# Opening projection loop of the even layer: order of small-column and index-query matmuls, early weight splits, and the constant loads

A Trainium2 kernel in Tile, reviewed for correctness before it was run.

## The reference

~~~python
import math
import jax
import jax.numpy as jnp
from jax import lax
import numpy as np
D_MODEL = 2048
BATCH = 1
SEQ = 512
DEPTH = 2
EPS = 1e-6
POOL_WINDOWS = (2, 4, 8, 16)
POOL_GROUPS = len(POOL_WINDOWS)
POOL_WIDTH = D_MODEL // 2
POOL_GC = POOL_WIDTH // POOL_GROUPS
DSA_HEADS = 16
DSA_HEAD_DIM = 64
DSA_WIDTH = DSA_HEADS * DSA_HEAD_DIM
IDX_HEADS = 16
IDX_DIM = 64
DSA_MAX_TOPK = 256
Q_BLOCK = 128
SWA_Q_HEADS = 32
SWA_KV_HEADS = 4
SWA_HEAD_DIM = 64
SWA_WIDTH = SWA_Q_HEADS * SWA_HEAD_DIM
WINDOW = 128
NUM_BUCKETS = 32
MAX_DISTANCE = 1024
BIAS_HEADS = 32
EVEN_SPLITS = (POOL_WIDTH, POOL_WIDTH,
               DSA_WIDTH, DSA_HEAD_DIM, DSA_HEAD_DIM,
               DSA_WIDTH,
               IDX_HEADS * IDX_DIM, IDX_DIM, IDX_HEADS)
EVEN_IN = sum(EVEN_SPLITS)
EVEN_OUT_IN = POOL_WIDTH + DSA_WIDTH
ODD_SPLITS = (SWA_WIDTH, SWA_KV_HEADS * SWA_HEAD_DIM, SWA_KV_HEADS * SWA_HEAD_DIM, SWA_WIDTH)
ODD_IN = sum(ODD_SPLITS)
kernel_name = "hybrid_pool_dsa_swa_sink_block"
def rms_norm(x, g):
    xf = x.astype(jnp.float32)
    y = xf * lax.rsqrt(jnp.mean(xf * xf, axis=-1, keepdims=True) + EPS) * g.astype(jnp.float32)
    return y.astype(x.dtype)
def split_cols(h, sizes):
    return jnp.split(h, np.cumsum(sizes)[:-1].tolist(), axis=-1)
def t5_bucket(n):
    n = jnp.maximum(n, 0)
    max_exact = NUM_BUCKETS // 2
    nf = jnp.maximum(n, 1).astype(jnp.float32)
    large = max_exact + (jnp.log(nf / max_exact) / math.log(MAX_DISTANCE / max_exact)
                         * (NUM_BUCKETS - max_exact)).astype(jnp.int32)
    large = jnp.minimum(large, NUM_BUCKETS - 1)
    return jnp.where(n < max_exact, n, large)
def causal_multiscale_pool(a):
    B, T, G, C = a.shape
    cs = jnp.cumsum(a.astype(jnp.float32), axis=1)
    csp = jnp.concatenate([jnp.zeros((B, 1, G, C), jnp.float32), cs], axis=1)
    t = jnp.arange(T)
    outs = []
    for g, w in enumerate(POOL_WINDOWS):
        lo = jnp.maximum(t + 1 - w, 0)
        s = csp[:, t + 1, g] - csp[:, lo, g]
        cnt = (t + 1 - lo).astype(jnp.float32)
        outs.append(s / cnt[None, :, None])
    return jnp.stack(outs, axis=2).astype(a.dtype)
def dsa_attention(q, k, v, iq, ik, iw, rel_bias, topk):
    B, T, H, d = q.shape
    nb = T // Q_BLOCK
    scale = DSA_HEAD_DIM ** -0.5
    keys = jnp.arange(T)
    def to_blocks(z):
        return jnp.swapaxes(z.reshape((B, nb, Q_BLOCK) + z.shape[2:]), 0, 1)
    def block_fn(args):
        qb, iqb, iwb, start = args
        pos_q = start + jnp.arange(Q_BLOCK)
        s_idx = jnp.einsum('bqhe,bse->bqhs', iqb, ik).astype(jnp.float32) * (IDX_DIM ** -0.5)
        score = jnp.einsum('bqhs,bqh->bqs', jax.nn.relu(s_idx), iwb.astype(jnp.float32))
        score = jnp.where(keys[None, None, :] <= pos_q[None, :, None], score, -jnp.inf)
        _, idx = lax.top_k(score, topk)
        valid = idx <= pos_q[None, :, None]
        kg = jax.vmap(lambda kk, ii: kk[ii])(k, idx)
        vg = jax.vmap(lambda vv, ii: vv[ii])(v, idx)
        logits = jnp.einsum('bqhd,bqkd->bhqk', qb, kg).astype(jnp.float32) * scale
        bias = rel_bias[t5_bucket(pos_q[None, :, None] - idx)][..., :H]
        logits = logits + jnp.transpose(bias, (0, 3, 1, 2)).astype(jnp.float32)
        logits = jnp.where(valid[:, None], logits, -jnp.inf)
        p = jax.nn.softmax(logits, axis=-1).astype(vg.dtype)
        return jnp.einsum('bhqk,bqkd->bqhd', p, vg)
    starts = jnp.arange(nb) * Q_BLOCK
    out = lax.map(block_fn, (to_blocks(q), to_blocks(iq), to_blocks(iw), starts))
    return jnp.swapaxes(out, 0, 1).reshape(B, T, H, d)
def swa_sink_attention(q, k, v, sinks, rel_bias):
    B, T, HQ, d = q.shape
    HKV = k.shape[2]
    G = HQ // HKV
    W = WINDOW
    nb = T // W
    qb = q.reshape(B, nb, W, HKV, G, d)
    def with_prev(z):
        zb = z.reshape(B, nb, W, HKV, d)
        prev = jnp.concatenate([jnp.zeros_like(zb[:, :1]), zb[:, :-1]], axis=1)
        return jnp.concatenate([prev, zb], axis=2)
    kw, vw = with_prev(k), with_prev(v)
    logits = jnp.einsum('bnqhgd,bnkhd->bnhgqk', qb, kw).astype(jnp.float32) * (d ** -0.5)
    i = jnp.arange(W)
    j = jnp.arange(2 * W)
    dist = W + i[:, None] - j[None, :]
    bias = rel_bias[t5_bucket(dist)][..., :HQ]
    bias = jnp.transpose(bias, (2, 0, 1)).reshape(HKV, G, W, 2 * W).astype(jnp.float32)
    in_window = (dist >= 0) & (dist < W)
    has_prev = (jnp.arange(nb)[:, None, None] > 0) | (j[None, None, :] >= W)
    mask = in_window[None] & has_prev
    logits = jnp.where(mask[None, :, None, None], logits + bias, -jnp.inf)
    sink = jnp.broadcast_to(sinks.astype(jnp.float32).reshape(HKV, G)[None, None, :, :, None, None],
                            (B, nb, HKV, G, W, 1))
    p = jax.nn.softmax(jnp.concatenate([logits, sink], axis=-1), axis=-1)[..., :-1]
    out = jnp.einsum('bnhgqk,bnkhd->bnqhgd', p.astype(vw.dtype), vw)
    return out.reshape(B, T, HQ * d)
def even_layer(x, norm_g, w_in, pool_w, pool_scale, q_gain, k_gain, w_out, rel_bias):
    B, T, _ = x.shape
    h = rms_norm(x, norm_g) @ w_in
    p_in, p_gate, dq, dk, dv, d_gate, iq, ik, iw = split_cols(h, EVEN_SPLITS)
    pa = p_in.reshape(B, T, POOL_GROUPS, POOL_GC)
    pooled = causal_multiscale_pool(pa) - pa
    py = jnp.einsum('btgc,gcd->btgd', pooled, pool_w) * pool_scale.reshape(POOL_GROUPS, POOL_GC)
    py = jax.nn.silu(p_gate) * py.reshape(B, T, POOL_WIDTH)
    q = rms_norm(dq.reshape(B, T, DSA_HEADS, DSA_HEAD_DIM), q_gain)
    k = rms_norm(dk, k_gain)
    iq = iq.reshape(B, T, IDX_HEADS, IDX_DIM)
    iw = iw * (IDX_HEADS ** -0.5)
    topk = min(DSA_MAX_TOPK, T // 4)
    o = dsa_attention(q, k, dv, iq, ik, iw, rel_bias, topk)
    dy = jax.nn.silu(d_gate) * o.reshape(B, T, DSA_WIDTH)
    return x + jnp.concatenate([py, dy], axis=-1) @ w_out
def odd_layer(x, norm_g, w_in, q_gain, k_gain, sinks, w_out, rel_bias):
    B, T, _ = x.shape
    h = rms_norm(x, norm_g) @ w_in
    q, k, v, gate = split_cols(h, ODD_SPLITS)
    q = rms_norm(q.reshape(B, T, SWA_Q_HEADS, SWA_HEAD_DIM), q_gain)
    k = rms_norm(k.reshape(B, T, SWA_KV_HEADS, SWA_HEAD_DIM), k_gain)
    v = v.reshape(B, T, SWA_KV_HEADS, SWA_HEAD_DIM)
    o = swa_sink_attention(q, k, v, sinks, rel_bias)
    return x + (jax.nn.silu(gate) * o) @ w_out
def setup_inputs(seed: int = 0) -> dict:
    key = jax.random.key(seed)
    ks = jax.random.split(key, 16)
    n_even = (DEPTH + 1) // 2
    n_odd = DEPTH // 2
    nrm = jax.random.normal
    f32 = jnp.float32
    return {
        "x": nrm(ks[0], (BATCH, SEQ, D_MODEL), f32),
        "rel_bias": 0.5 * nrm(ks[1], (NUM_BUCKETS, BIAS_HEADS), f32),
        "even_norm": 1.0 + 0.02 * nrm(ks[2], (n_even, D_MODEL), f32),
        "even_w_in": nrm(ks[3], (n_even, D_MODEL, EVEN_IN), f32) * D_MODEL ** -0.5,
        "even_pool_w": nrm(ks[4], (n_even, POOL_GROUPS, POOL_GC, POOL_GC), f32) * POOL_GC ** -0.5,
        "even_pool_scale": 1.0 + 0.02 * nrm(ks[5], (n_even, POOL_WIDTH), f32),
        "even_q_gain": 1.0 + 0.02 * nrm(ks[6], (n_even, DSA_HEAD_DIM), f32),
        "even_k_gain": 1.0 + 0.02 * nrm(ks[7], (n_even, DSA_HEAD_DIM), f32),
        "even_w_out": nrm(ks[8], (n_even, EVEN_OUT_IN, D_MODEL), f32) * EVEN_OUT_IN ** -0.5,
        "odd_norm": 1.0 + 0.02 * nrm(ks[9], (n_odd, D_MODEL), f32),
        "odd_w_in": nrm(ks[10], (n_odd, D_MODEL, ODD_IN), f32) * D_MODEL ** -0.5,
        "odd_q_gain": 1.0 + 0.02 * nrm(ks[11], (n_odd, SWA_HEAD_DIM), f32),
        "odd_k_gain": 1.0 + 0.02 * nrm(ks[12], (n_odd, SWA_HEAD_DIM), f32),
        "odd_sinks": nrm(ks[13], (n_odd, SWA_Q_HEADS), f32),
        "odd_w_out": nrm(ks[14], (n_odd, SWA_WIDTH, D_MODEL), f32) * SWA_WIDTH ** -0.5,
    }
def reference(x, rel_bias, even_norm, even_w_in, even_pool_w, even_pool_scale, even_q_gain,
              even_k_gain, even_w_out, odd_norm, odd_w_in, odd_q_gain, odd_k_gain, odd_sinks,
              odd_w_out):
    for layer in range(DEPTH):
        i = layer // 2
        if layer % 2 == 0:
            x = even_layer(x, even_norm[i], even_w_in[i], even_pool_w[i], even_pool_scale[i],
                           even_q_gain[i], even_k_gain[i], even_w_out[i], rel_bias)
        else:
            x = odd_layer(x, odd_norm[i], odd_w_in[i], odd_q_gain[i], odd_k_gain[i],
                          odd_sinks[i], odd_w_out[i], rel_bias)
    return x
_drawn_inputs = setup_inputs
def setup_inputs(seed=0):
    import zlib
    import numpy as np
    out = dict(_drawn_inputs(seed))
    spreads = {}
    factors = {'even_norm': 4.275,
     'even_pool_scale': 7.772,
     'even_q_gain': 8.0,
     'even_k_gain': 8.0,
     'odd_norm': 8.0,
     'odd_q_gain': 8.0,
     'odd_k_gain': 8.0,
     'odd_sinks': 43.528}
    for name, (base, spread) in spreads.items():
        noise = np.random.default_rng([zlib.crc32(name.encode()), seed]).standard_normal(out[name].shape)
        drawn = base * np.exp(spread * noise) if base else spread * noise
        out[name] = jnp.asarray(drawn.astype(out[name].dtype))
    for name, factor in factors.items():
        out[name] = (out[name] * factor).astype(out[name].dtype)
    return out
~~~

## The kernel before

This version passed the check below.

Parts that the change does not touch are left out, as marked.

~~~python
import math
from contextlib import ExitStack
import numpy as np
import concourse.bass as bass
import concourse.tile as tile
from concourse import mybir
from concourse.masks import make_identity
from concourse._compat import with_exitstack
F32 = mybir.dt.float32
F32R = mybir.dt.float32r
BF16 = mybir.dt.bfloat16
AF = mybir.ActivationFunctionType
OP = mybir.AluOpType
AX = mybir.AxisListType
P = 128
T = 512
D = 2048
NK = D // P
NT = T // P
EPS = 1e-6
NEG = -1e30
TAKEN = -3e38
TOPK = 128
POOL_W = (2, 4, 8, 16)
E_IN = 5328
O_IN = 4608
P_IN, P_GATE, DQ, DK, D_GATE, IQ, IK = 0, 1024, 2048, 3072, 3200, 4224, 5248
OQ, OK, OG = 0, 2048, 2560
@with_exitstack
def trunk(ctx, tc, x, rel_bias, even_norm, even_w_in, even_pool_w, even_pool_scale, even_q_gain,
# ... lines 31 to 33 left out
    V, S, G, PE = nc.vector, nc.scalar, nc.gpsimd, nc.tensor
    cst = ctx.enter_context(tc.tile_pool(name="cst", bufs=1))
    sb = ctx.enter_context(tc.tile_pool(name="sb", bufs=2))
    ps = ctx.enter_context(tc.tile_pool(name="ps", bufs=1, space=bass.MemoryType.PSUM))
    dr = ctx.enter_context(tc.tile_pool(name="dr", bufs=1, space=bass.MemoryType.DRAM))
    ctx.enter_context(tc.manual_schedule())
    def bank(tag):
        return ps.tile([P, 512], F32, tag=tag, name=f"ps_{tag}", bufs=2)
    def s2k():
        return sb.tile([P, 512], F32, tag="s2", name="s2", bufs=4)
    def pt():
        return sb.tile([P, 512], F32R, tag="pt", name="pt", bufs=4)
# ... lines 46 to 55 left out
    RAW, HALVES, AHEAD = 3, 6, 4
# ... lines 57 to 61 left out
    def load_to(n):
        while done["load"] < min(n, len(loads)):
            i = done["load"]
            raw = sb.tile([P, 1024], F32, tag="wr", name="wr", bufs=RAW)
            for view, src in loads[i]:
                if src is None:
                    G.memset(view(raw), 0.0)
                else:
                    nc.sync.dma_start(out=view(raw), in_=src)
            raws[i] = raw
            done["load"] += 1
    def split_to(n):
        while done["split"] < min(n, 2 * len(loads)):
# ... lines 75 to 77 left out
            hi = sb.tile([P, 512], F32R, tag="wh", name="wh", bufs=HALVES)
            lo = sb.tile([P, 512], F32R, tag="wl", name="wl", bufs=HALVES)
# ... lines 80 to 90 left out
    def plan_rows(w, ncols, c0, k0):
        return plan([(lambda r: r.rearrange("p (k c) -> p k c", k=2),
                      ap(w, k0 * P * ncols + c0, [[ncols, P], [P * ncols, 2], [1, 512]]))])
    def view(n, k):
        split_to(n + 1)
        flush(("w", n))
        return [t.rearrange("p (k c) -> p k c", k=k) for t in parts[n]]
    def mm3(o, wh, wl, xh, xl, start, stop):
        PE.matmul(o, wh, xh, start=start, stop=False)
        PE.matmul(o, wh, xl, start=False, stop=False)
        PE.matmul(o, wl, xh, start=False, stop=stop)
    queue, deferred = [], []
    count = {"queued": 0, "done": 0}
    def col_job(acts, w, ncols, c0, finish, hook=None, t0=0):
        us = [plan_cols(w, ncols, c0, k0) for k0 in (0, 8)]
        def run():
            acc = bank("acc")
            for k in range(NK):
                u = us[k // 8] + k % 8 // 4
                hi, lo = view(u, 4)
                a = acts[k]
                flush(("split", id(a)))
                mm3(acc[:, :T - t0], hi[:, k % 4, :], lo[:, k % 4, :], a[:, 0, t0:], a[:, 1, t0:], k == 0, k == NK - 1)
                if k % 4 == 0:
                    split_to(u + 1 + AHEAD)
                if hook:
                    hook(k)
                if k == NK - 1:
                    finish(acc)
                yield
        queue.append(run())
        count["queued"] += NK
    def row_job(acts, w, ncols, c0, banks, finish, hook=None):
        us = [plan_rows(w, ncols, c0, k0) for k0 in range(0, NK, 2)]
        def run():
            acc = [bank(t) for t in banks]
            for k in range(NK):
                n = us[k // 2] + k % 2
                u = view(n, 1)
                split_to(n + 1 + AHEAD)
                a = acts[k]
                flush(("split", id(a)))
                for i in range(NT):
                    for n, (xx, ww) in enumerate(((0, 0), (1, 0), (0, 1))):
                        PE.matmul(acc[i], a[:, xx, i * P:(i + 1) * P], u[ww][:, 0, :],
                                  start=(k == 0 and n == 0), stop=(k == NK - 1 and n == 2))
                    if hook and i == 0:
                        hook(k)
                    if k == NK - 1:
                        finish(acc, i)
                    yield
        queue.append(run())
        count["queued"] += NT * NK
    def tick():
        for d in deferred:
            d[0] -= 1
        while deferred and deferred[0][0] <= 0:
            deferred.pop(0)[2]()
    def pump(n):
        while n > 0 and queue:
            if next(queue[0], "end") == "end":
                queue.pop(0)
# ... lines 153 to 158 left out
    def later(n, f, tag=None):
        at = next((i for i, d in enumerate(deferred) if d[0] > n), len(deferred))
        deferred.insert(at, [n, tag, f])
    def flush(tag=None):
        while True:
            at = next((i for i, d in enumerate(deferred) if tag is None or d[1] == tag), None)
            if at is None:
                return
            deferred.pop(at)[2]()
    xs = {}
    for c in range(4):
        for i in range(NT):
            xs[i, c] = sb.tile([P, 512], F32, tag="y", name="xs", bufs=16)
    def load_x(c, c0=0, c1=512):
        for i in range(NT):
            nc.sync.dma_start(out=xs[i, c][:, c0:c1], in_=x2[i * P:(i + 1) * P, c * 512 + c0:c * 512 + c1])
    def small_unit(k0, n=4):
        v4 = lambda r: r.rearrange("p (k c) -> p k c", k=4)
# ... lines 177 to 179 left out
                views.append((lambda r, j=j, a=a, b=b: v4(r)[:, j:j + n, a:b],
                              ap(w_in0, (k0 + j) * P * E_IN + c, [[E_IN, P], [P * E_IN, n], [1, b - a]])))
        return plan(views)
    small_us, iq_us = {}, {}
    small_us[0] = small_unit(0, 2)
    iq_us[0, 0] = plan([(lambda r, j=j: r.rearrange("p (k c) -> p k c", k=8)[:, j:j + 4, :],
                         ap(w_in0, j * P * E_IN + IQ, [[E_IN, P], [P * E_IN, 4], [1, P]])) for j in (0, 4)])
    small_us[1] = small_unit(4)
    small_us[2] = small_unit(8)
    iq_us[0, 1] = plan_cols(w_in0, E_IN, IQ, 8)
    small_us[3] = small_unit(12)
    x_first = {}
    def load_first(k, queue):
        x_first[k] = s2k()
        queue.dma_start(out=x_first[k].rearrange("p (i c) -> p i c", i=NT),
                          in_=ap(x2, k * P, [[D, P], [P * D, NT], [1, P]]))
    vrow = sb.tile([P, 512], F32, tag="gt", name="vrow", bufs=2)[0:40, 0:P]
    nc.scalar.dma_start(out=vrow[0:NK], in_=ap(even_norm, 0, [[P, NK], [1, P]]))
    load_first(0, nc.sync)
    load_first(1, nc.scalar)
    load_to(2)
    load_x(0, 256, 512)
    load_to(3)
    load_x(0, 0, 256)
    load_x(1)
    ident = cst.tile([P, P], F32, name="ident")
    make_identity(nc, ident)
    flip = cst.tile([P, P], F32, name="flip")
    G.memset(flip, 0.0)
    G.affine_select(out=flip, in_=flip, compare_op=OP.not_equal, fill=1.0, base=1 - P, pattern=[[1, P]],
                    channel_multiplier=1)
    vecs = cst.tile([P, 40], F32, name="vecs")
    gain0, gain1, pscale = vecs[:, 0:16], vecs[:, 16:32], vecs[:, 32:40]
    qg0 = cst.tile([P, 1], F32, name="qg0")
    qg1 = cst.tile([P, 1], F32, name="qg1")
    kg0 = cst.tile([P, 64], F32, name="kg0")
    kg1 = cst.tile([P, 64], F32, name="kg1")
    sinks = cst.tile([P, 32], F32, name="sinks")
    relb = cst.tile([33, 32], F32, name="relb")
    for r0, n, src in ((16, NK, odd_norm), (32, 8, even_pool_scale)):
        nc.scalar.dma_start(out=vrow[r0:r0 + n], in_=ap(src, 0, [[P, n], [1, P]]))
    warm = cst.tile([P, 1], F32, name="warm")
    G.memset(warm, 0.0)
    S.activation(warm, warm, AF.Tanh)
    def load_constants():
        for h in range(2):
            nc.sync.dma_start(out=qg0[h * 64:(h + 1) * 64], in_=ap(even_q_gain, 0, [[1, 64], [1, 1]]))
            nc.sync.dma_start(out=qg1[h * 64:(h + 1) * 64], in_=ap(odd_q_gain, 0, [[1, 64], [1, 1]]))
        nc.sync.dma_start(out=kg0, in_=ap(even_k_gain, 0, [[0, P], [1, 64]]))
        nc.sync.dma_start(out=kg1, in_=ap(odd_k_gain, 0, [[0, P], [1, 64]]))
        nc.sync.dma_start(out=sinks, in_=ap(odd_sinks, 0, [[0, P], [1, 32]]))
        nc.sync.dma_start(out=relb[0:32, :], in_=rel_bias)
    mhalf = cst.tile([P, 32], F32, name="mhalf")
    G.memset(mhalf, -0.5)
    halves = cst.tile([P, 2], BF16, name="halves")
    G.memset(halves, 0.0)
    G.memset(halves[0:64, 0:1], 1.0)
    G.memset(halves[64:128, 1:2], 1.0)
    G.memset(relb, 1.0)
    cinv = cst.tile([P, 4, 16], F32, name="cinv")
    cnt = cst.tile([P, 16], F32, name="cnt")
    G.iota(cnt, pattern=[[1, 16]], base=1, channel_multiplier=0, allow_small_or_imprecise_dtypes=True)
    for g, w in enumerate(POOL_W):
        V.tensor_scalar(out=cinv[:, g, :], in0=cnt, scalar1=float(w), scalar2=None, op0=OP.min)
    V.reciprocal(out=cinv, in_=cinv)
    def rsqrt(v, n, name):
        r = cst.tile([P, n], F32, name=name + "r", tag="rs_r", bufs=2)
        u = cst.tile([P, n], F32, name=name + "u", tag="rs_u", bufs=2)
        G.tensor_tensor(out=r, in0=v, in1=mhalf[:, :n], op=OP.pow)
        G.tensor_tensor(out=u, in0=r, in1=v, op=OP.mult)
        G.tensor_tensor(out=u, in0=u, in1=r, op=OP.mult)
        G.tensor_scalar(out=u, in0=u, scalar1=-0.5, scalar2=1.5, op0=OP.mult, op1=OP.add)
        o = cst.tile([P, n], F32, name=name, tag="rs_o", bufs=4)
        G.tensor_tensor(out=o, in0=r, in1=u, op=OP.mult)
        return o
    def head_scale(ss, rstd, rstd2, shape, extra, name):
        n = shape[0] * shape[1]
        v = cst.tile([P, n], F32, name=name + "v", tag="rs_v", bufs=2)
        v3 = v.rearrange("p (a b) -> p a b", a=shape[0])
        V.tensor_tensor(out=v3, in0=ss, in1=rstd2[:, :, None].to_broadcast([P, shape[0], shape[1]]),
                        op=OP.mult)
        G.tensor_scalar(out=v, in0=v, scalar1=1.0 / 64, scalar2=EPS, op0=OP.mult, op1=OP.add)
        r = rsqrt(v, n, name)
        o = cst.tile([P, n], F32, name=name + "o", tag="hs_o", bufs=4)
        o3 = o.rearrange("p (a b) -> p a b", a=shape[0])
        G.tensor_tensor(out=o3, in0=r.rearrange("p (a b) -> p a b", a=shape[0]),
                        in1=rstd[:, :, None].to_broadcast([P, shape[0], shape[1]]), op=OP.mult)
        if extra != 1.0:
            G.tensor_scalar(out=o, in0=o, scalar1=extra, scalar2=None, op0=OP.mult)
        return o3
    def token_scales(ssq, name):
        v = cst.tile([P, NT], F32, name=name + "v")
        V.tensor_scalar(out=v, in0=ssq, scalar1=1.0 / D, scalar2=EPS, op0=OP.mult, op1=OP.add)
        r = rsqrt(v, NT, name)
        rstd = cst.tile([P, NT], F32, name=name + "rstd")
        rstd2 = cst.tile([P, NT], F32, name=name + "rstd2")
        rh = cst.tile([P, NT], F32, name=name + "rh")
# ... lines 277 to 279 left out
        R = cst.tile([P, 512], F32, tag="R", name=name + "R", bufs=1)
        back = [cst.tile([P, NT], F32, name=name + n) for n in ("back", "back2")]
        def spread(tag):
            b = bank(tag)
            for i in range(NT):
                PE.matmul(b[:, i * P:(i + 1) * P], rh[:, i:i + 1].to_broadcast([P, P]), ident,
                          start=True, stop=True)
            S.copy(R, b)
            b = bank(tag)
            PE.matmul(b[:, 0:NT], flip, rstd, start=True, stop=True)
            V.tensor_copy(out=back[0], in_=b[:, 0:NT])
            V.tensor_tensor(out=back[1], in0=back[0], in1=back[0], op=OP.mult)
# ... lines 292 to 296 left out
    def stack(src, t0, n, scale=None, then=None):
        q = sb.tile([P, 2, 512], F32R, tag="qS", name="qS", bufs=3)
        half = [(slice(h * 64, h * 64 + 64), slice(64 - h * 64, 128 - h * 64)) for h in range(2)]
        for h, (a, o) in enumerate(half):
            if scale is None:
                S.copy(rev(q[a, h, :n]), fwd(src[a, t0:t0 + n]))
            else:
                S.activation(rev(q[a, h, :n]), fwd(src[a, t0:t0 + n]), AF.Copy, scale=scale[a, 0:1])
        def low():
            for h, (a, o) in enumerate(half):
                if scale is None:
                    V.tensor_tensor(out=rev(q[o, h, :n]), in0=fwd(src[a, t0:t0 + n]),
# ... lines 309 to 317 left out
    def silu(src, R, then):
        u = s2k()
        t = sb.tile([P, 512], F32, tag="gt", name="gt", bufs=2)
# ... lines 321 to 327 left out
    def y_tile(k):
        y[k] = sb.tile([P, 512], F32, tag="y", name="y", bufs=16)
        return y[k]
    def split_tile(src, name):
        a = sb.tile([P, 2, 512], F32R, tag="h", name=name, bufs=16)
# ... lines 333 to 336 left out
    D_EXP, D_SUM, D_NORM = (4, 5), 8, 11
    W_LG, W_V0, W_V1 = 0.67, 0.1, 0.8
    class Pair:
# ... lines 340 to 343 left out
        def start(self):
            for h in range(2):
                l = self.pool.tile([P, self.off[-1]], F32, tag="L", name="L", bufs=4)
                self.L.append(l)
            self.fill(self.L)
        def logits(self, h, q, rq, grow):
            l = self.L[h]
            nmx = cst.tile([P, NT], F32, tag="nmx", name="nmx", bufs=4)
            ss = cst.tile([P, NT], F32, tag="ss", name="ss", bufs=4)
            rs = cst.tile([P, NT], F32, tag="rs", name="rs", bufs=4)
            es = cst.tile([P, NT], F32, tag="es", name="es", bufs=4)
# ... lines 355 to 362 left out
            for step in self.products:
                s = bank("S")
                for b, dst, n, k0, kn, kt in step:
                    for part in range(2):
                        PE.matmul(s[:, dst:dst + kn], q[:, h, b * P:(b + 1) * P], kt()[:, part, k0:k0 + kn],
                                  start=part == 0, stop=part == 1)
                for b, dst, n, k0, kn, kt in step:
# ... lines 370 to 379 left out
                if self.sink is not None:
                    V.tensor_scalar(out=m, in0=m, scalar1=self.sink(h), scalar2=-1.0, op0=OP.max, op1=OP.mult)
                def exps(b0=b0, b1=b1, last=step is self.products[-1]):
                    for b in range(b0, b1):
                        lb = l[:, self.off[b]:self.off[b + 1]]
                        S.activation(lb, lb, AF.Exp, bias=nmx[:, b:b + 1], scale=1.0, accum_out=ss[:, b:b + 1])
                    if last and self.sink is not None:
                        S.activation(es, nmx, AF.Exp, bias=self.sink(h), scale=1.0)
                later(D_EXP[self.sink is not None], exps, self)
# ... lines 389 to 392 left out
        def values(self):
# ... lines 394 to 397 left out
            for n0 in range(0, len(us), 2):
                grp = us[n0:n0 + 2]
                tb = bank("T")
                for n, u in enumerate(grp):
                    for h in range(2):
                        PE.transpose(tb[:, (2 * n + h) * P:(2 * n + h + 1) * P], self.L[h][:, u[1]:u[1] + P], ident)
                w = 256 * len(grp)
                hi, lo = pt(), pt()
# ... lines 406 to 417 left out
        def products_of(self, n0, grp, hi, lo):
            flush((self, n0))
            for n, u in enumerate(grp):
                half = u[0] // 2
                if half not in self.ob:
                    self.ob[half] = bank("O")
                o = self.ob[half][:, u[0] % 2 * 256:u[0] % 2 * 256 + 256]
                for part in range(2):
                    PE.matmul(o, self.vals(u[2]), (hi, lo)[part][:, n * 256:(n + 1) * 256],
                              start=u[3] and part == 0, stop=u[4] and part == 1)
                if u[4] and u[0] % 2 == 1:
                    self.combine(half)
        def combine(self, half):
            o4 = self.ob[half].rearrange("p (b h q) -> p b h q", b=2, h=2)
            t = sb.tile([P, 2, P], F32, tag="ot", name="ot", bufs=2)
# ... lines 433 to 440 left out
            later(2, adds, (self, "y"))
    def q_job(acts, w, ncols, c0, gain, qs, j, scales):
        def finish(acc):
            q = stack(acc, 0, 512, gain)
# ... lines 445 to 454 left out
            def stats():
                b = bank("T")
                for i in range(NT):
                    for n in range(3):
                        PE.matmul(b[:, 2 * i:2 * i + 2], s3[n][:, i * P:(i + 1) * P], halves,
                                  start=n == 0, stop=n == 2)
                def scale():
# ... lines 462 to 465 left out
            later(16, stats)
        col_job(acts, w, ncols, c0, finish)
    def attend(pairs, qs, grow, pumps, before, after, mid=None):
        n = len(pairs)
        for j in range(n + 1):
# ... lines 471 to 478 left out
            if j:
                vl = pairs[j - 1].values()
            total = max(0, pumps(j) - count["done"])
            nl, nv = 2 * len(pairs[0].products), 2 * -(-len(pairs[0].units) // 2)
            steps = [(W_LG * i / nl, lg) for i in range(nl)] + [(W_V0 + W_V1 * i / nv, vl) for i in range(nv)]
            flush("after")
            spent = 0
            for at, g in sorted(steps, key=lambda t: t[0]):
                pump(int(at * total) - spent)
                spent = max(spent, int(at * total))
                next(g, None)
                if mid and g is lg and at == steps[nl - 1][0]:
                    later(2, lambda j=j: mid(j))
            for g in (lg, vl):
# ... lines 493 to 498 left out
    lay0 = tc.tile_pool(name="lay0", bufs=1)
    l0 = lay0.__enter__()
    kT = l0.tile([P, 2, 512], F32R, name="kT")
    vv = l0.tile([P, NT, P], F32R, name="vv")
    MO = (0, 128, 384, 768, 1280)
    mask = l0.tile([P, 1280], BF16, name="mask")
# ... lines 505 to 507 left out
    mix_scope = tc.tile_pool(name="mix", bufs=1)
    mx = mix_scope.__enter__()
    ikT = mx.tile([P, 2, 512], F32R, name="ikT")
    SO = {1: 0, 2: 256, 3: 640}
    score = mx.tile([P, 1152], F32, name="score")
# ... lines 513 to 517 left out
    x1 = dr.tile([T, D], F32, name="x1")
    acts = {}
    def x_tile(k):
        b = bank("O")
        for i in range(NT):
            src = x_first[k][:, i * P:(i + 1) * P] if k in x_first else xs[i, k // 4][:, k % 4 * P:(k % 4 + 1) * P]
            PE.transpose(b[:, i * P:(i + 1) * P], src, ident)
        a = sb.tile([P, 2, 512], F32R, tag="h", name="h", bufs=16)
        S.activation(a[:, 0, :], b, AF.Copy, scale=gain0[:, k:k + 1])
        V.scalar_tensor_tensor(out=a[:, 1, :], in0=b, scalar=gain0[:, k:k + 1], in1=rd(a[:, 0, :]),
                               op0=OP.mult, op1=OP.subtract)
        acts[k] = a
    rv0 = dr.tile([16, 640], F32, name="rv0")
    rv1 = dr.tile([32, 512], F32, name="rv1")
    def bias_rows(oh, n0, n1, heads, dst):
        n = n1 - n0
        t = sb.tile([P, 512], F32, tag="gt", name="oh", bufs=2)
        nc.sync.dma_start(out=t[0:33, :n], in_=oh[:, n0:n1])
        def product():
            b = bank("O")
            PE.matmul(b[0:heads, :n], relb[:, 0:heads], t[0:33, :n], start=True, stop=True)
            later(1, lambda: keep(b))
        def keep(b):
            S.copy(t[0:heads, :n], b[0:heads, :n])
            nc.sync.dma_start(out=dst[:, n0:n1], in_=t[0:heads, :n])
        later(3, product)
    def bias_tile(pool, rv, ncols, h, n):
        g = pool.tile([P, n], F32, tag="G", name="G", bufs=2)
        nc.sync.dma_start(out=g, in_=ap(rv, h * ncols, [[1, P], [1, n]]))
        return g
    small_ps = [bank("S"), bank("S"), bank("T"), bank("T")]
    iq_ps = [bank("acc")]
    ssq_p = cst.tile([P, NT, 4], F32, name="ssq_p")
    s_half = [small_us[k // 4] + k % 4 // 2 for k in range(NK)]
    q_half = [iq_us[0, k // 8] + k % 8 // 4 for k in range(NK)]
    iq_st = []
    for j in range(1, 8):
        col_job(acts, w_in0, E_IN, IQ + j * P, lambda acc: stack(acc, 0, 384, then=iq_st.append),
                t0=P)
    split_to(1)
    def vectors(r0, r1):
        vb = bank("O")
        PE.transpose(vb[:, 0:r1], vrow[0:r1], ident[0:r1, 0:r1])
        V.tensor_copy(out=vecs[:, r0:r1], in_=vb[:, r0:r1])
    vectors(0, NK)
    x_tile(0)
    flush()
    split_to(max(s_half[0], q_half[0]) + 1)
    flush()
    x_tile(1)
    for k in range(NK):
        sh, sl = view(s_half[k], 2)
        ih, il = view(q_half[k], 4)
        a = acts[k]
        mm3(iq_ps[0][:, :384], ih[:, k % 4, :], il[:, k % 4, :], a[:, 0, P:], a[:, 1, P:], k == 0, k == NK - 1)
        if k + 2 < NK:
            x_tile(k + 2)
        n = min(k + 3, NK - 1)
        split_to(max(s_half[n], q_half[n]) + 1 + k + 3 - n)
        for i in range(NT):
            for n, (xx, ww) in enumerate(((0, sh), (1, sh), (0, sl))):
                PE.matmul(small_ps[i][:, 0:256], a[:, xx, i * P:(i + 1) * P], ww[:, k % 2, :],
                          start=(k == 0 and n == 0), stop=(k == NK - 1 and n == 2))
        tick()
        if k == 1:
            load_x(2)
            vectors(NK, 40)
            V.tensor_scalar(out=pscale, in0=pscale, scalar1=2.0, scalar2=None, op0=OP.mult)
        if k == 3:
            load_x(3)
        if k == 6:
            load_constants()
        if k in (7, 8, 13):
            bias_rows(*{7: (onehot0, 0, 512, 16, rv0), 8: (onehot0, 512, 640, 16, rv0),
                        13: (onehot1, 0, 512, 32, rv1)}[k])
        if 3 <= k < 11:
            for m in (2 * (k - 3), 2 * (k - 3) + 1):
                sq = rd(pt())
                S.activation(sq, xs[m % 4, m // 4], AF.Square, accum_out=ssq_p[:, m % 4, m // 4:m // 4 + 1])
        if k == 11:
            ssq = cst.tile([P, NT], F32, name="ssq")
            V.reduce_sum(out=ssq, in_=ssq_p, axis=AX.X)
            rstd, rstd2, R, spread, back0 = token_scales(ssq, "n0")
    qs0 = {}
    pw = even_pool_w.rearrange("l g c d -> (l g c) d")
    pooled, pws = {}, {}
    def pool_in(g, half):
        def finish(acc):
            a = mx.tile([P, 528], F32, tag="pa", name="pa", bufs=1)
            G.memset(a[:, 0:16], 0.0)
            V.tensor_tensor(out=a[:, 16:528], in0=acc, in1=R, op=OP.mult)
            prev, w = a, 1
            for n in range(g + 1):
                t = mx.tile([P, 528], F32, tag="pss", name="pss", bufs=2)
                lo = 2 * w - 1
                G.tensor_tensor(out=t[:, lo:528], in0=prev[:, lo:528], in1=prev[:, lo - w:528 - w], op=OP.add)
                prev, w = t, 2 * w
            hi, lo = pt(), pt()
            d = s2k()
            def differ():
                G.tensor_tensor(out=d[:, 0:16], in0=prev[:, 16:32], in1=cinv[:, g, :], op=OP.mult)
                G.tensor_tensor(out=d[:, 0:16], in0=d[:, 0:16], in1=a[:, 16:32], op=OP.subtract)
                V.scalar_tensor_tensor(out=d[:, 16:512], in0=prev[:, 32:528], scalar=1.0 / w, in1=a[:, 32:528],
                                       op0=OP.mult, op1=OP.subtract)
            later(2 * g + 4, differ)
            def parted():
                S.copy(hi, d)
                V.tensor_tensor(out=lo, in0=d, in1=rd(hi), op=OP.subtract)
            later(2 * g + 6, parted)
            pooled[g, half] = (hi, lo)
            if half == 0:
                raw = s2k()
                nc.sync.dma_start(out=raw.rearrange("p (k d) -> p k d", k=2),
                                  in_=ap(pw, g * 256 * 256, [[256, P], [P * 256, 2], [1, 256]]))
                ph = mx.tile([P, 512], F32R, tag="ph", name="ph", bufs=1)
                pl = mx.tile([P, 512], F32R, tag="pl", name="pl", bufs=1)
# ... lines 634 to 637 left out
                pws[g] = [t.rearrange("p (k d) -> p k d", k=2) for t in (ph, pl)]
        col_job(acts, w_in0, E_IN, P_IN + (2 * g + half) * P, finish)
    def pool_gate(g, m):
        def finish(acc):
            def mix(gt):
                ph, pl = pws[g]
                b = bank("O")
                for k in range(2):
                    mm3(b, ph[:, k, m * P:(m + 1) * P], pl[:, k, m * P:(m + 1) * P], *pooled[g, k],
                        k == 0, k == 1)
                V.scalar_tensor_tensor(out=y_tile(2 * g + m), in0=b, scalar=pscale[:, 2 * g + m:2 * g + m + 1],
                                       in1=gt, op0=OP.mult, op1=OP.mult)
            silu(acc, R, mix)
        col_job(acts, w_in0, E_IN, P_GATE + (2 * g + m) * P, finish)
    scales = lambda: back0
    for g in range(4):
        pool_in(g, 0)
        pool_in(g, 1)
        if g > 1:
            q_job(acts, w_in0, E_IN, DQ + (g - 2) * P, qg0, qs0, g - 2, scales)
        pool_gate(g, 0)
        pool_gate(g, 1)
    gates, ready = {}, set()
    def gated(j, k, last):
        if j in gates and j in ready:
            ready.discard(j)
            G.tensor_tensor(out=y[k], in0=y[k], in1=gates.pop(j), op=OP.mult)
            if k >= last:
                give(k)
    def gate_job(acts, w, ncols, c0, j, R, hook=None):
        def finish(acc):
            silu(acc, R, lambda t: (gates.__setitem__(j, t), gated(j, 8 + j, 14)))
        col_job(acts, w, ncols, c0, finish, hook)
    ya = {}
    def give(k):
        ya[k] = split_tile(y[k], "yh")
    base0 = count["queued"]
    q_job(acts, w_in0, E_IN, DQ + 2 * P, qg0, qs0, 2, scales)
    for j in range(8):
        if 0 < j < 6:
            q_job(acts, w_in0, E_IN, DQ + (j + 2) * P, qg0, qs0, j + 2, scales)
        gate_job(acts, w_in0, E_IN, D_GATE + j * P, j, R, (lambda k: 11 < k and give(k - 12)) if j == 7 else None)
    x1n = {}
    acts1 = {}
    res = {}
    ssq1_p = cst.tile([P, NT, 4], F32, name="ssq1_p")
    def x1_tile(k):
        b = bank("acc")
        for i in range(NT):
            PE.transpose(b[:, i * P:(i + 1) * P], x1n[i, k // 4][:, k % 4 * P:(k % 4 + 1) * P], ident)
        a = sb.tile([P, 2, 512], F32R, tag="h", name="h1", bufs=16)
        acts1[k] = a
# ... lines 690 to 694 left out
    def out0_job(s, banks):
        def finish(acc, i):
            t = sb.tile([P, 512], F32, tag="y", name="x1n", bufs=16)
            x1n[i, s] = t
            V.tensor_tensor(out=t, in0=acc[i], in1=res[i], op=OP.add)
            nc.sync.dma_start(out=x1[i * P:(i + 1) * P, s * 512:(s + 1) * 512], in_=t)
            later(2, lambda: S.activation(rd(pt()), t, AF.Square, accum_out=ssq1_p[:, i, s:s + 1]))
        def hook(k):
            if s == 0 and k + 4 < 14:
                give(k + 4)
            if s == 3 and 0 < k < 13:
                x1_tile(k - 1)
            if k in (8, 9, 10, 11):
                i = k - 8
                res[i] = s2k()
                nc.sync.dma_start(out=res[i], in_=x2[i * P:(i + 1) * P, s * 512:(s + 1) * 512])
        row_job(ya, w_out0, D, s * 512, banks, finish, hook)
    for s in range(4):
        out0_job(s, ("T", "T", "O", "O") if s % 2 else ("acc", "S", "S", "acc"))
    kv0 = count["queued"]
    row_job(acts1, w_in1, O_IN, OK, ("S", "S", "T", "T"), lambda kv, i: i == NT - 1 and kv_done(kv),
            lambda k: k in (1, 2, 3, 4) and x1_tile(k + 11))
    qs1 = {}
    sc1 = {}
    scales1 = lambda: sc1["back"]
    split_to(done["split"] + 4)
    stack(iq_ps[0], 0, 384, then=iq_st.append)
    ssk = cst.tile([P, NT], F32, name="ssk")
    iwf = mx.tile([P, NT, 16], F32, name="iwf")
    iw = mx.tile([P, NT, 16], F32, name="iw")
    rw = cst.tile([P, NT], F32, name="rw")
    kdt = sb.tile([P, NT, 256], F32, tag="qS", name="kdt", bufs=3)
# ... lines 727 to 731 left out
    for i in range(NT):
        S.activation(sqk[:, i * 64:(i + 1) * 64], small_ps[i][:, 0:64], AF.Square, accum_out=ssk[:, i:i + 1])
    for i in range(NT):
        S.activation(vv[:, i, 0:64], small_ps[i][:, 64:128], AF.Copy, scale=rstd[:, i:i + 1])
    def small_a():
        kst["rk"] = head_scale(ssk[:, :, None], rstd, rstd2, (NT, 1), 1.0, "rk0")
        for i in range(NT):
            p = small_ps[i]
            V.tensor_scalar(out=kd3[i][:, 0, :, :], in0=p[:, None, 128:192].to_broadcast([P, 2, 64]),
                            scalar1=rstd[:, i:i + 1], scalar2=None, op0=OP.mult)
            V.tensor_scalar(out=iwf[:, i, :], in0=p[:, 192:208], scalar1=rstd[:, i:i + 1],
                            scalar2=rw[:, i:i + 1], op0=OP.mult, op1=OP.mult)
    def small_b():
        for i in range(NT):
            p = small_ps[i]
            V.scalar_tensor_tensor(out=vv[:, i, 64:128], in0=p[:, 64:128], scalar=rstd[:, i:i + 1],
                                   in1=rd(vv[:, i, 0:64]), op0=OP.mult, op1=OP.subtract)
    def small_c():
        for i in range(NT):
            for r in range(2):
                V.scalar_tensor_tensor(out=kd3[i][:, 1, r, :], in0=small_ps[i][:, 0:64],
                                       scalar=kst["rk"][:, i, 0:1], in1=kg0, op0=OP.mult, op1=OP.mult)
    later(2, small_a)
    later(4, small_b)
    later(10, small_c)
    def key_pair():
        for n, t in ((0, ikT), (1, kT)):
            b = bank("O")
            for i in range(NT):
                PE.transpose(b[:, i * P:(i + 1) * P], kds[i][:, n * P:(n + 1) * P], ident)
            def parted(b=b, t=t):
                S.copy(t[:, 0, :], b)
                V.tensor_tensor(out=t[:, 1, :], in0=b, in1=rd(t[:, 0, :]), op=OP.subtract)
            later(1, parted)
    def flip_weights():
        b = bank("O")
        PE.matmul(b[:, 0:64], flip, iwf.rearrange("p i h -> p (i h)"), start=True, stop=True)
        later(1, lambda: V.tensor_copy(out=iw.rearrange("p i h -> p (i h)"), in_=b[:, 0:64]))
    pump(6)
# ... lines 771 to 775 left out
    def index_scores(j):
        q = iq_st[j]
        for h in range(2):
            for b in (1, 2, 3):
                n = (b + 1) * P
                s = bank("S")
                for part in range(2):
                    PE.matmul(s[:, :n], q[:, h, (b - 1) * P:b * P], ikT[:, part, :n],
                              start=part == 0, stop=part == 1)
                r = s2k()
# ... lines 786 to 802 left out
    for b in (1, 2, 3):
        c = score[:, SO[b]:SO[b] + (b + 1) * P]
        for _ in range(TOPK // 8):
            m8 = cst.tile([P, 8], F32, tag="m8", name="m8", bufs=2)
            V.max(out=m8, in_=c)
            V.match_replace(out=c, in_to_replace=m8, in_values=c, imm_value=TAKEN)
            pump(3)
# ... lines 810 to 817 left out
    att_scope = tc.tile_pool(name="att0", bufs=1)
# ... lines 819 to 832 left out
    units0 = [(b, MO[b] + c * P, c, c == 0, c == b) for b in range(NT) for c in range(b + 1)]
    prod0 = [[(b, 0, (b + 1) * P, 0, max((b + 1) * P, 256), lambda: kT)] for b in range(NT)]
    pairs = [Pair(at, NT, MO, units0, 0, fill0(j), prod0, lambda c: vv[:, c, :], yk=8 + j) for j in range(8)]
    load_bias0(0)
# ... lines 837 to 850 left out
    lay1 = tc.tile_pool(name="lay1", bufs=1)
    l1 = lay1.__enter__()
    kn = l1.tile([P, NT, 4, 64], F32, name="kn")
    vv1 = l1.tile([P, NT, 4, P], F32R, name="vv1")
    kts = {}
    def kv_done(kv):
        rstd, rstd2 = sc1["rstd"], sc1["rstd2"]
        ssk1 = cst.tile([P, NT, 4], F32, name="ssk1")
# ... lines 859 to 872 left out
    def key_tile(g, tag):
        b = bank(tag)
        for i in range(NT):
            PE.transpose(b[0:64, i * P:(i + 1) * P], kn[:, i, g, :], ident)
        t = l1.tile([P, 2, 512], F32R, tag="kT", name="kT1", bufs=1)
        for h in range(2):
# ... lines 879 to 890 left out
    for j in range(16):
        if 0 < j < 14:
            q_job(acts1, w_in1, O_IN, OQ + (j + 2) * P, qg1, qs1, j + 2, scales1)
        gate1_job(j, (lambda k: 11 < k and give(k - 12)) if j == 15 else None)
    pump_to(kv0 + 3 * NT)
    ssq1 = cst.tile([P, NT], F32, name="ssq1")
# ... lines 897 to 899 left out
    spread("O")
    pump_to(kv0 + NT * NK + 14)
    key_tile(0, "O")
    G1 = {}
    def load_bias1(j):
        for h in range(2):
            G1[j, h] = bias_tile(l1, rv1, 512, 2 * j + h, 384)
    units1 = [(b, b * 256 + c * P, max(b - 1, 0) + c if b else 0, c == 0, c == 1 or b == 0)
              for b in range(NT) for c in range(1 if b == 0 else 2)]
    def prods1(g):
        return [[(b, b % 2 * 256, 256, max(b - 1, 0) * P, 256, lambda: kts[g]) for b in (b0, b0 + 1)]
                for b0 in (0, 2)]
    cur = {}
# ... lines 913 to 927 left out
    def mid1(j):
        if j % 4 == 3 and j < 15:
            key_tile(j // 4 + 1, "S")
    def grow1(h, b, lb):
# ... lines 932 to 935 left out
    def out_job(s, banks):
        def finish(acc, i):
            r = res[i]
            V.tensor_tensor(out=r, in0=acc[i], in1=r, op=OP.add)
            nc.sync.dma_start(out=o2[i * P:(i + 1) * P, s * 512:(s + 1) * 512], in_=r)
        def hook(k):
            if s == 0 and k + 4 < 14:
# ... lines 943 to 956 left out
_INS = ["x", "rel_bias", "even_norm", "even_w_in", "even_pool_w", "even_pool_scale", "even_q_gain",
# ... lines 958 to 973 left out
def kernel(**inputs):
# ... lines 975 to 980 left out
    for name, v in given:
        arrays[f"in_{name}"] = v
        args.append(nc.dram_tensor(f"in_{name}", v.shape, mybir.dt.from_np(v.dtype), kind="ExternalInput").ap())
    args.append(nc.dram_tensor("out_0", (1, T, D), F32, kind="ExternalOutput").ap())
# ... lines 985 to 989 left out
~~~

## The change

The opening loop projects the input, scaled by `gain0` only, onto two sets of columns at once: the narrow columns (key, value, index key, index weights) and the first 128 index-query columns. The new version runs the narrow matmuls of step `k` first and the index-query matmuls of step `k - 1` after them. The tensor engine can then start on the first weight half, while the index-query half gets one more step to arrive and be split. It also builds the second activation tile before the next splits and issues the `relb` load first among the constants, because the bias products are its earliest user.

~~~diff
--- before.py
+++ after.py
@@ -221,15 +221,15 @@
     warm = cst.tile([P, 1], F32, name="warm")
     G.memset(warm, 0.0)
     S.activation(warm, warm, AF.Tanh)
     def load_constants():
+        nc.sync.dma_start(out=relb[0:32, :], in_=rel_bias)
         for h in range(2):
             nc.sync.dma_start(out=qg0[h * 64:(h + 1) * 64], in_=ap(even_q_gain, 0, [[1, 64], [1, 1]]))
             nc.sync.dma_start(out=qg1[h * 64:(h + 1) * 64], in_=ap(odd_q_gain, 0, [[1, 64], [1, 1]]))
         nc.sync.dma_start(out=kg0, in_=ap(even_k_gain, 0, [[0, P], [1, 64]]))
         nc.sync.dma_start(out=kg1, in_=ap(odd_k_gain, 0, [[0, P], [1, 64]]))
         nc.sync.dma_start(out=sinks, in_=ap(odd_sinks, 0, [[0, P], [1, 32]]))
-        nc.sync.dma_start(out=relb[0:32, :], in_=rel_bias)
     mhalf = cst.tile([P, 32], F32, name="mhalf")
     G.memset(mhalf, -0.5)
     halves = cst.tile([P, 2], BF16, name="halves")
     G.memset(halves, 0.0)
@@ -561,24 +561,27 @@
         V.tensor_copy(out=vecs[:, r0:r1], in_=vb[:, r0:r1])
     vectors(0, NK)
     x_tile(0)
     flush()
-    split_to(max(s_half[0], q_half[0]) + 1)
+    x_tile(1)
+    split_to(q_half[0] + 1)
     flush()
-    x_tile(1)
-    for k in range(NK):
-        sh, sl = view(s_half[k], 2)
-        ih, il = view(q_half[k], 4)
-        a = acts[k]
-        mm3(iq_ps[0][:, :384], ih[:, k % 4, :], il[:, k % 4, :], a[:, 0, P:], a[:, 1, P:], k == 0, k == NK - 1)
+    for k in range(NK + 1):
+        if k < NK:
+            sh, sl = view(s_half[k], 2)
+            a = acts[k]
+            for n, (xx, ww) in enumerate(((0, sh), (1, sh), (0, sl))):
+                for i in range(NT):
+                    PE.matmul(small_ps[i][:, 0:256], a[:, xx, i * P:(i + 1) * P], ww[:, k % 2, :],
+                              start=(k == 0 and n == 0), stop=(k == NK - 1 and n == 2))
+        if k:
+            ih, il = view(q_half[k - 1], 4)
+            mm3(iq_ps[0][:, :384], ih[:, (k - 1) % 4, :], il[:, (k - 1) % 4, :], acts[k - 1][:, 0, P:],
+                acts[k - 1][:, 1, P:], k == 1, k == NK)
         if k + 2 < NK:
             x_tile(k + 2)
         n = min(k + 3, NK - 1)
-        split_to(max(s_half[n], q_half[n]) + 1 + k + 3 - n)
-        for i in range(NT):
-            for n, (xx, ww) in enumerate(((0, sh), (1, sh), (0, sl))):
-                PE.matmul(small_ps[i][:, 0:256], a[:, xx, i * P:(i + 1) * P], ww[:, k % 2, :],
-                          start=(k == 0 and n == 0), stop=(k == NK - 1 and n == 2))
+        split_to(max(s_half[n], q_half[n]) + 1 + min(k, NK - 1) + 3 - n)
         tick()
         if k == 1:
             load_x(2)
             vectors(NK, 40)
~~~

## The check

The check is the build for the chip, then a run in the instruction-level simulator with its race detector on. The run must end, and the outputs must be finite and agree with the reference within bounds. The ways it can end:

A. it passes
B. a data race: two accesses to the same memory (SBUF, PSUM or DRAM) that nothing orders, a PSUM bank conflict among them
C. a semaphore race: a wait that different increments can meet, or an increment or clear that is not ordered with a wait and can change what the wait sees
D. deadlock or hang: instructions wait on each other for ever, whether the build finds the cycle, the simulator stops, or the run times out
E. NaN or inf turns up in an output or on the way
F. wrong values: finite, but they differ from the reference by more than the check allows
G. a read of memory that was never written or still holds another tile's data, or an access out of bounds
H. the build refuses the kernel: no space, an operand or instruction that the hardware rules do not allow, or a check of the builder such as low-precision accumulation
I. the chip stops the program with an error

## The review, before the run

**Weight halves, the riskiest place.** `wh` and `wl` have `HALVES` = 6 slots, so from half 6 on each half needs a slot that an earlier half has released. The index-query reads now come one trip later, so lifetimes must be counted again.

- By plan order, `s_half` is 0,0,1,1,4,4,5,5,6,6,7,7,10,10,11,11.
- `q_half` is 2 for k 0–3, 3 for 4–7, 8 for 8–11 and 9 for 12–15.
- New last-read trips: half 0 at 1, half 1 at 3, half 2 at 4, half 3 at 8, half 4 at 5, half 5 at 7, half 6 at 9, half 7 at 11, half 8 at 12, half 9 at 16.
- `split_to` reaches 3 at trip 0, 5 at trip 1, 6 at trip 3, 9 at trip 5, 11 at trip 9, 12 at trip 11, then 13, 14 and 15 at trips 13, 14 and 15.

Reuse:
- Halves 6, 7 and 8 are split in trip 5, over 0, 1 and 2 (last read in trips 1, 3 and 4).
- Halves 9 and 10 are split in trip 9, over 4 and 5 (trips 5 and 7).
- Half 11 is split in trip 11, over 3 (trip 8).
- Halves 12, 13 and 14 are split in trips 13–15, over 6, 7 and 8 (trips 9, 11 and 12).

Every overwrite follows its last read in code order. The tightest case, 8 over 2, has one trip to spare. Within a trip, the matmuls also precede `split_to`.

**After the loop.** Trip 16 asks for 12 + min(16, 15) + 3 - 15 = 15, so it splits nothing. `done["split"]` is 15, as before. `split_to(done["split"] + 4)` therefore splits 15–18 exactly as the earlier version did. Half 9's last read is now the index-query group in trip 16, still ahead of these splits. Half 18 waits for half 12, read in the later `pump(6)`; that wait is unchanged.

**PSUM groups.** `small_ps` occupies four banks (S, S, T, T) and `iq_ps[0]` a fifth. The Trainium skill's PSUM page says a starting matmul clears the written bits of its whole bank in the quadrants it writes. Each bank holds only one open group, so exchanging the `n` and `i` loops is safe. Narrow groups start at `k == 0 and n == 0` and stop at `k == NK - 1 and n == 2`. The index group starts at `k == 1` and stops at `k == NK`, which is step 15. Each accumulator sees the same addends in the same order, so top-k selection should not move.

**Activation tiles.** Trip k reads `acts[k]`, built two trips earlier; tiles 0 and 1 are built before the loop. `x_tile(1)` needs `gain0`, written by `vectors(0, NK)`, and `x_first[1]`, requested earlier. Its O bank waits only for the copy in `vectors`. The `h` tag has 16 slots for 16 tiles.

**The seventeenth trip.** `if k < NK` guards the narrow part, and `k + 2 < NK` stops `x_tile`. None of the `k ==` or range conditions after `tick()` match 16. Besides the index-query matmuls of step 15, only `tick()` has an effect. The deferred product from `bias_rows` at k = 13 now comes due at trip 16 rather than at the first pumped tick. It takes an O bank after the last `x_tile` (trip 13), and `keep` follows on the next tick, before any key transposes need both O banks. No deferred low part is pending in trip 16.

**Constants.** `G.memset(relb, 1.0)` precedes the call to `load_constants` at k = 6, and the DMA still writes rows 0–31 after it. Row 32 keeps 1.0. The first product runs at trip 10, and Tile orders it behind the DMA.

**Names.** `n` is reused by the inner enumerate but reassigned with `n = min(k + 3, NK - 1)` before `split_to`. `sh`, `sl` and `a` are not used in trip 16.

Shapes, dtypes and pool sizes are unchanged. Least trust: slot reuse of halves 2, 3 and 9 under the one-step lag, which the counts close.

A 95%, B 1%, C 0.5%, D 1.5%, E 0.3%, F 0.7%, G 0.6%, H 0.3%, I 0.1%.

Forecast: A.

## The result

The version passed the check. It also gave the right result on a Trainium2 chip.

## An earlier try

An earlier version of this change deadlocked:

~~~text
DeadlockException: Deadlock detected!
Tile wh_740 (needed by I-742, InstTensorCopy from kernel.py::80) is waiting for a slot of tag 'wh' (without tag= or offset=, a tile's tag is its name) of pool 'sb' (bufs=6); all of that tag's slots are held by wh_694, wh_715, wh_722, wh_731, wh_734, wh_737.
Tile ps_O_823 (needed by I-824, InstMatmult from kernel.py::289) is waiting for a slot of tag 'O' of pool 'ps' (bufs=2); all of that tag's slots are held by ps_O_725, ps_O_817.
If the tiles on a line above must be live at the same time, raise bufs= for their tag or give some of them another tag.
  line 988, in kernel: with tile.TileContext(nc) as tc:
~~~

From that version to this one:

~~~diff
--- before.py
+++ after.py
@@ -574,19 +574,19 @@
                     PE.matmul(small_ps[i][:, 0:256], a[:, xx, i * P:(i + 1) * P], ww[:, k % 2, :],
                               start=(k == 0 and n == 0), stop=(k == NK - 1 and n == 2))
         if k:
             ih, il = view(q_half[k - 1], 4)
             mm3(iq_ps[0][:, :384], ih[:, (k - 1) % 4, :], il[:, (k - 1) % 4, :], acts[k - 1][:, 0, P:],
                 acts[k - 1][:, 1, P:], k == 1, k == NK)
         if k + 2 < NK:
             x_tile(k + 2)
         n = min(k + 3, NK - 1)
-        split_to(max(s_half[n], q_half[n]) + 1 + k + 3 - n)
+        split_to(max(s_half[n], q_half[n]) + 1 + min(k, NK - 1) + 3 - n)
         tick()
         if k == 1:
             load_x(2)
             vectors(NK, 40)
             V.tensor_scalar(out=pscale, in0=pscale, scalar1=2.0, scalar2=None, op0=OP.mult)
         if k == 3:
             load_x(3)
         if k == 6:
             load_constants()
~~~

## Which parts matter

Each of these was run through the same check:

- the change without its part at lines 225 to 225 (from `for h in range(2):`) of the kernel before: gave wrong values ("output 0 (1, 512, 2048): relative error 5.677e-02 (under 2e-2 is asked for); farthest at (0, 170, 1577): -35.19274139404297 for 8.575389862060547")
- the change without its part at lines 565 to 572 (from `split_to(max(s_half[0], q_half[0]) + 1)`) of the kernel before: was refused by the build ("  line 981, in kernel: with tile.TileContext(nc) as tc:")
- the change without its part at lines 576 to 580 (from `split_to(max(s_half[n], q_half[n]) + 1 + k + 3 - n)`) of the kernel before: deadlocked ("DeadlockException: Deadlock detected! / Tile wh_944 (needed by I-946, InstTensorCopy from kernel.py::80) is waiting for a slot of tag 'wh' (without tag= or offset=, a tile's tag is its name) of pool 'sb' (bufs=6); all of that tag's slots are held by wh_862, wh_895, wh_914, wh_935, wh_938, wh_941. / Tile ps_O_1027 (needed by I-1028, InstMatmult from kernel.py::289) is waiting for a slot of tag 'O' of pool 'ps' (bufs=2); all of that tag's slots are held by ps_O_1021, ps_O_929.")

## Why

**The split count on leaving the loop.** This decides the case, and the earlier try isolates it, because its diff changes one line.

- The loop now has a seventeenth trip, `for k in range(NK + 1):`. In it `n` is 15 and `max(s_half[n], q_half[n])` is 11.
- The earlier try asked for 11 + 1 + 16 + 3 - 15 = 16 halves. The passing version, with `min(k, NK - 1)`, asks for 15, which trip 15 has already reached.
- After the loop, `split_to(done["split"] + 4)` then makes halves 15–18, as the kernel before did. The earlier try made 16–19.
- With `HALVES` = 6, half 18 needs the slot of half 12 and half 19 that of half 13.
- The opening plans six units, two halves each, so halves 12–15 belong to the first queued column job. That job reads half 12 at k = 0–3 and half 13 at k = 4–7.
- `pump(6)` issues k = 0–5. Half 12 is finished there; half 13 is not.

The message fits. `wh_731`, `wh_734`, `wh_737` and `wh_740` are evenly spaced, as four splits in a row would be, and the last of them waits.

**The cycle, in code order.** The bank `ps_O_725` is numbered before those four splits. It fits the `bias_rows` product of k = 13, which comes due at the tick of trip 16. Its reader, `S.copy(t[0:heads, :n], b[0:heads, :n])` in `keep`, is issued one tick later, after the splits. Next come the second matmul of `spread` (line 289, the waiter for an O bank) and then the last reads of half 13.

The split copy waits for those last reads, which sit behind the `spread` matmul on the tensor engine. That matmul waits for an O bank. The bank comes free only after a ScalarE copy, `keep` or `S.copy(R, b)`. The cycle closes if the line-80 copy for half 19 also runs on ScalarE. Line 80 and the call of `spread` are left out above, so this last link, and the place of the `spread` matmul ahead of those last reads, are inferred.

The passing version still has the extra tick, so that alone does not deadlock.

**Slot reuse inside the loop.** Index-query reads come one trip later. The tightest reuse is half 8 over 2 (split in trip 5, last read in trip 4). In every trip the matmuls precede `split_to`, so each waiter stands after its holder's last read.

**Accumulation groups.** Each accumulator has its own bank. The narrow part is guarded by `if k < NK`. The index group opens at `k == 1` and closes at `k == NK`, so it covers steps 0–15 once.

**Runs with a part left out.**
- Without lines 576–580, the old tail follows the new head. It asks for 16 again and also repeats the narrow matmuls. It deadlocked at the same two source lines, but it mixes two changes.
- Without the insertion at line 225, the `relb` load is gone altogether, since the old load stays deleted. `G.memset(relb, 1.0)` then stands, and the values are finite and wrong. This shows that the load is needed, not that its new place is.
- Without lines 565–572, no code shown writes `small_ps`. The build refused it, but the printed line gives no reason.

**Not settled.** Moving `x_tile(1)` alone, dropping the tick of trip 16, larger `HALVES`, or keeping `relb` last were not run. No time is shown, so no gain is either.

## On a chip

The version also gave the right result on a Trainium2 chip, so correctness there is not open for that run. The Trainium skill's PSUM page says that data and written bits persist from the previous kernel; the code meets this by opening each changed group with `start`, whereas how much time the new order saves rests on nothing shown.

## The review in hindsight

The forecast was right, and the deciding step is in it: "Trip 16 asks for 12 + min(16, 15) + 3 - 15 = 15, so it splits nothing", followed by "Half 18 waits for half 12, read in the later `pump(6)`; that wait is unchanged." That is exactly the quantity that separates this version from the earlier try.

The review did not say how thin the margin was. One more split would have made half 19 wait for half 13, whose last read at k = 7 lies past the six steps of `pump(6)`. The review named "slot reuse of halves 2, 3 and 9" as the place of least trust. The runs point instead to the count on leaving the loop.

It correctly saw that the `bias_rows` product moves into trip 16 and takes an O bank there. It closed that with "before any key transposes need both O banks", which leaves out `spread`, the O-bank user named in the deadlock message. The call of `spread` in this layer is left out above, so that gap could be only partly seen.

## What to carry to other kernels

When a loop gets an extra trip so that one stage can lag, evaluate every expression in the loop variable at that trip, run-ahead counts included; guarding the compute alone is not enough. Then follow the allocation count past the loop: with a fixed number of slots, one extra tile moves the wait to the next holder to be released, and that holder's last read must not itself depend on the waiter, be it through its data or, where each engine's order is fixed as by `tc.manual_schedule()` here, through an instruction ahead of it on its engine. Where the loop also runs deferred work, as with `tick()` here, an extra trip means an extra tick, so see which deferred work now takes a bank earlier and when its reader is issued.
